# Gate and up expert weights loaded in two halves of the contraction, with several hand-off semaphores merged

A Trainium2 kernel in raw Bass, reviewed for correctness before it was run.

## The reference

~~~python
import math
import jax
import jax.numpy as jnp
from jax import lax
import numpy as np
D_MODEL = 1024
BATCH = 1
SEQ = 128
DEPTH = 1
DEC_BATCH = 1
DEC_SEQ = 256
PAST_LEN = 128
GRID_W = 64
D_SSM = 512
SSM_GROUP = 16
N_SSM_GROUPS = D_SSM // SSM_GROUP
SSM_STATE = 64
N_DIR = 2
D_GMLP = D_MODEL - D_SSM
GMLP_HEADS = 4
GMLP_HEAD_DIM = D_GMLP // GMLP_HEADS
CHUNK = 128
D_MIX = D_SSM + D_GMLP
D_IN = D_SSM + 2 * D_GMLP
N_EXPERTS = 16
N_EXPERT_GROUPS = 4
EXPERTS_PER_GROUP = N_EXPERTS // N_EXPERT_GROUPS
TOP_K = 2
D_EXPERT = 512
N_MOD = 6
EPS = 1e-6
DT_MIN = 1e-3
DT_MAX = 1e-1
kernel_name = "hybrid_s5_gmlp_grouped_moe_diffusion_step"
def _rmsnorm(x, w):
    xf = x.astype(jnp.float32)
    y = xf * lax.rsqrt(jnp.mean(xf * xf, axis=-1, keepdims=True) + EPS)
    return (y * w.astype(jnp.float32)).astype(x.dtype)
def _lin_combine(left, right):
    a_l, b_l = left
    a_r, b_r = right
    return a_r * a_l, a_r * b_l + b_r
def _scan_direction(ug, abar, bbar, cm, s0, reverse):
    L = ug.shape[1]
    bu = jnp.einsum('gnh,blgh->blgn', bbar, ug)
    first = L - 1 if reverse else 0
    last = 0 if reverse else L - 1
    bu = bu.at[:, first].add(abar[None] * s0)
    a = jnp.broadcast_to(abar, bu.shape)
    _, s = lax.associative_scan(_lin_combine, (a, bu), axis=1, reverse=reverse)
    y = jnp.real(jnp.einsum('ghn,blgn->blgh', cm, s))
    return y, s[:, last]
def _ssm_mixer(u, s0, a_re, a_im, log_dt, b_re, b_im, c_re, c_im, d, w_glu):
    bsz, L = u.shape[0], u.shape[1]
    f32 = jnp.float32
    A = lax.complex(a_re.astype(f32), a_im.astype(f32))
    dt = jnp.exp(log_dt.astype(f32))[..., None]
    abar = jnp.exp(A * dt)
    bbar = ((abar - 1.0) / A)[..., None] * lax.complex(b_re.astype(f32), b_im.astype(f32))
    cm = lax.complex(c_re.astype(f32), c_im.astype(f32))
    uf = u.astype(f32)
    ug = uf.reshape(bsz, L, N_SSM_GROUPS, SSM_GROUP).astype(jnp.complex64)
    y_f, s_f = _scan_direction(ug, abar[0], bbar[0], cm[0], s0[:, 0], False)
    y_b, s_b = _scan_direction(ug, abar[1], bbar[1], cm[1], s0[:, 1], True)
    y = (y_f + y_b).reshape(bsz, L, D_SSM) + d.astype(f32) * uf
    y = jax.nn.gelu(y)
    y = y * jax.nn.sigmoid(y @ w_glu.astype(f32))
    st = jnp.stack([s_f, s_b], axis=1)
    return y.astype(u.dtype), jnp.real(st), jnp.imag(st)
def _gmlp_mixer(u, v, ln_w, ln_b, w_s, b_s):
    bsz, L = u.shape[0], u.shape[1]
    vf = v.astype(jnp.float32)
    mu = jnp.mean(vf, axis=-1, keepdims=True)
    var = jnp.mean(jnp.square(vf - mu), axis=-1, keepdims=True)
    vn = ((vf - mu) * lax.rsqrt(var + EPS) * ln_w.astype(jnp.float32) + ln_b.astype(jnp.float32)).astype(u.dtype)
    vc = vn.reshape(bsz, L // CHUNK, CHUNK, GMLP_HEADS, GMLP_HEAD_DIM)
    s = jnp.einsum('hpq,bcqhd->bcphd', w_s, vc) + jnp.transpose(b_s)[None, None, :, :, None]
    return u * s.reshape(bsz, L, D_GMLP)
def _moe(h, router_w, router_b, w_gate, w_up, w_down):
    T = h.shape[0]
    scores = jax.nn.sigmoid((h @ router_w).astype(jnp.float32))
    sel = scores + router_b.astype(jnp.float32)
    grouped = sel.reshape(T, N_EXPERT_GROUPS, EXPERTS_PER_GROUP)
    gscore = lax.top_k(grouped, TOP_K)[0].sum(-1)
    g = jnp.argmax(gscore, axis=-1)
    in_group = jnp.take_along_axis(grouped, g[:, None, None], axis=1)[:, 0]
    _, loc = lax.top_k(in_group, TOP_K)
    expert = g[:, None] * EXPERTS_PER_GROUP + loc
    w = jnp.take_along_axis(scores, expert, axis=1)
    w = w / jnp.sum(w, axis=-1, keepdims=True)
    gates = jnp.sum(jax.nn.one_hot(expert, N_EXPERTS, dtype=jnp.float32) * w[..., None], axis=1)
    hg = jnp.einsum('td,edf->tef', h, w_gate)
    hu = jnp.einsum('td,edf->tef', h, w_up)
    act = jax.nn.silu(hg) * hu * gates[..., None].astype(h.dtype)
    return jnp.einsum('tef,efd->td', act, w_down)
def _layer(x, mod, s0, lp, router_w, router_b):
    shift1, scale1, gate1, shift2, scale2, gate2 = [m[:, None, :] for m in jnp.split(mod, N_MOD, axis=-1)]
    h = _rmsnorm(x, lp['norm1_w']) * (1.0 + scale1) + shift1
    z = h @ lp['w_in']
    u_ssm = z[..., :D_SSM]
    zg = jax.nn.gelu(z[..., D_SSM:])
    u_g, v_g = zg[..., :D_GMLP], zg[..., D_GMLP:]
    y_ssm, st_re, st_im = _ssm_mixer(u_ssm, s0, lp['a_re'], lp['a_im'], lp['log_dt'], lp['b_re'], lp['b_im'],
                                     lp['c_re'], lp['c_im'], lp['d'], lp['w_glu'])
    y_g = _gmlp_mixer(u_g, v_g, lp['ln_w'], lp['ln_b'], lp['w_s'], lp['b_s'])
    x = x + gate1 * (jnp.concatenate([y_ssm, y_g], axis=-1) @ lp['w_out'])
    h2 = _rmsnorm(x, lp['norm2_w']) * (1.0 + scale2) + shift2
    moe_out = _moe(h2.reshape(-1, D_MODEL), router_w, router_b, lp['w_gate'], lp['w_up'], lp['w_down'])
    x = x + gate2 * moe_out.reshape(x.shape)
    return x, st_re, st_im
def setup_inputs(seed: int = 0) -> dict:
    key = jax.random.key(seed)
    ks = jax.random.split(key, 32)
    f32 = jnp.float32
    nrm = lambda k, shape, s: jax.random.normal(k, shape, f32) * s
    n_idx = jnp.arange(SSM_STATE, dtype=f32)
    a_im_base = math.pi * n_idx
    return {
        "x_prompt": nrm(ks[0], (BATCH, SEQ, D_MODEL), 1.0),
        "x_sample": nrm(ks[1], (DEC_BATCH, DEC_SEQ, D_MODEL), 1.0),
        "c": nrm(ks[2], (DEC_BATCH, D_MODEL), 1.0),
        "state_ssm_re": nrm(ks[3], (DEC_BATCH, DEPTH, N_DIR, N_SSM_GROUPS, SSM_STATE), 0.1),
        "state_ssm_im": nrm(ks[4], (DEC_BATCH, DEPTH, N_DIR, N_SSM_GROUPS, SSM_STATE), 0.1),
        "c_ctx": nrm(ks[5], (D_MODEL,), 1.0),
        "norm1_w": 1.0 + nrm(ks[6], (DEPTH, D_MODEL), 0.02),
        "norm2_w": 1.0 + nrm(ks[7], (DEPTH, D_MODEL), 0.02),
        "w_mod": nrm(ks[8], (DEPTH, D_MODEL, N_MOD * D_MODEL), 0.5 * D_MODEL ** -0.5),
        "b_mod": nrm(ks[9], (DEPTH, N_MOD * D_MODEL), 0.02),
        "w_in": nrm(ks[10], (DEPTH, D_MODEL, D_IN), D_MODEL ** -0.5),
        "ssm_a_re": -0.5 + nrm(ks[11], (DEPTH, N_DIR, N_SSM_GROUPS, SSM_STATE), 0.01),
        "ssm_a_im": a_im_base + nrm(ks[12], (DEPTH, N_DIR, N_SSM_GROUPS, SSM_STATE), 0.01),
        "ssm_log_dt": jax.random.uniform(ks[13], (DEPTH, N_DIR, N_SSM_GROUPS), f32, math.log(DT_MIN), math.log(DT_MAX)),
        "ssm_b_re": nrm(ks[14], (DEPTH, N_DIR, N_SSM_GROUPS, SSM_STATE, SSM_GROUP), (0.5 / SSM_GROUP) ** 0.5),
        "ssm_b_im": nrm(ks[15], (DEPTH, N_DIR, N_SSM_GROUPS, SSM_STATE, SSM_GROUP), (0.5 / SSM_GROUP) ** 0.5),
        "ssm_c_re": nrm(ks[16], (DEPTH, N_DIR, N_SSM_GROUPS, SSM_GROUP, SSM_STATE), (0.5 / SSM_STATE) ** 0.5),
        "ssm_c_im": nrm(ks[17], (DEPTH, N_DIR, N_SSM_GROUPS, SSM_GROUP, SSM_STATE), (0.5 / SSM_STATE) ** 0.5),
        "ssm_d": nrm(ks[18], (DEPTH, D_SSM), 1.0),
        "w_glu": nrm(ks[19], (DEPTH, D_SSM, D_SSM), D_SSM ** -0.5),
        "gmlp_ln_w": 1.0 + nrm(ks[20], (DEPTH, D_GMLP), 0.02),
        "gmlp_ln_b": nrm(ks[21], (DEPTH, D_GMLP), 0.02),
        "gmlp_w_s": nrm(ks[22], (DEPTH, GMLP_HEADS, CHUNK, CHUNK), CHUNK ** -0.5),
        "gmlp_b_s": 1.0 + nrm(ks[23], (DEPTH, GMLP_HEADS, CHUNK), 0.02),
        "w_out": nrm(ks[24], (DEPTH, D_MIX, D_MODEL), D_MIX ** -0.5),
        "router_w": nrm(ks[25], (D_MODEL, N_EXPERTS), D_MODEL ** -0.5),
        "router_b": nrm(ks[26], (N_EXPERTS,), 0.01),
        "w_gate": nrm(ks[27], (DEPTH, N_EXPERTS, D_MODEL, D_EXPERT), D_MODEL ** -0.5),
        "w_up": nrm(ks[28], (DEPTH, N_EXPERTS, D_MODEL, D_EXPERT), D_MODEL ** -0.5),
        "w_down": nrm(ks[29], (DEPTH, N_EXPERTS, D_EXPERT, D_MODEL), D_EXPERT ** -0.5),
        "final_norm_w": 1.0 + nrm(ks[30], (D_MODEL,), 0.02),
    }
def reference(x_prompt, x_sample, c, state_ssm_re, state_ssm_im, c_ctx, norm1_w, norm2_w, w_mod, b_mod, w_in,
              ssm_a_re, ssm_a_im, ssm_log_dt, ssm_b_re, ssm_b_im, ssm_c_re, ssm_c_im, ssm_d, w_glu,
              gmlp_ln_w, gmlp_ln_b, gmlp_w_s, gmlp_b_s, w_out, router_w, router_b, w_gate, w_up, w_down,
              final_norm_w):
    f32 = jnp.float32
    bsz_p = x_prompt.shape[0]
    zero_state = lax.complex(jnp.zeros((bsz_p, N_DIR, N_SSM_GROUPS, SSM_STATE), f32),
                             jnp.zeros((bsz_p, N_DIR, N_SSM_GROUPS, SSM_STATE), f32))
    xp = x_prompt
    xs = x_sample
    new_re = []
    new_im = []
    for l in range(DEPTH):
        lp = {
            'norm1_w': norm1_w[l], 'norm2_w': norm2_w[l], 'w_in': w_in[l],
            'a_re': ssm_a_re[l], 'a_im': ssm_a_im[l], 'log_dt': ssm_log_dt[l],
            'b_re': ssm_b_re[l], 'b_im': ssm_b_im[l], 'c_re': ssm_c_re[l], 'c_im': ssm_c_im[l],
            'd': ssm_d[l], 'w_glu': w_glu[l], 'ln_w': gmlp_ln_w[l], 'ln_b': gmlp_ln_b[l],
            'w_s': gmlp_w_s[l], 'b_s': gmlp_b_s[l], 'w_out': w_out[l],
            'w_gate': w_gate[l], 'w_up': w_up[l], 'w_down': w_down[l],
        }
        mod_ctx = jax.nn.silu(c_ctx)[None, :] @ w_mod[l] + b_mod[l]
        xp, st_re, st_im = _layer(xp, mod_ctx, zero_state, lp, router_w, router_b)
        new_re.append(st_re)
        new_im.append(st_im)
        mod_lat = jax.nn.silu(c) @ w_mod[l] + b_mod[l]
        s0 = lax.complex(state_ssm_re[:, l].astype(f32), state_ssm_im[:, l].astype(f32))
        xs, _, _ = _layer(xs, mod_lat, s0, lp, router_w, router_b)
    y_prompt = _rmsnorm(xp, final_norm_w)
    y_sample = _rmsnorm(xs, final_norm_w)
    new_state_ssm_re = jnp.stack(new_re, axis=1)
    new_state_ssm_im = jnp.stack(new_im, axis=1)
    return (y_prompt, y_sample, new_state_ssm_re, new_state_ssm_im)
_drawn_inputs = setup_inputs
def setup_inputs(seed=0):
    import zlib
    import numpy as np
    out = dict(_drawn_inputs(seed))
    spreads = {}
    factors = {'state_ssm_re': 8.0,
     'state_ssm_im': 56.832,
     'norm1_w': 2.888,
     'ssm_a_re': 70.496,
     'ssm_c_re': 3.423,
     'ssm_c_im': 2.979,
     'gmlp_ln_w': 25.217,
     'gmlp_ln_b': 24.249,
     'gmlp_b_s': 21.552,
     'final_norm_w': 7.41,
     'norm2_w': 8.0,
     'router_b': 5.271}
    for name, (base, spread) in spreads.items():
        noise = np.random.default_rng([zlib.crc32(name.encode()), seed]).standard_normal(out[name].shape)
        drawn = base * np.exp(spread * noise) if base else spread * noise
        out[name] = jnp.asarray(drawn.astype(out[name].dtype))
    for name, factor in factors.items():
        out[name] = (out[name] * factor).astype(out[name].dtype)
    return out
~~~

## The kernel before

This version passed the check below.

Parts that the change does not touch are left out, as marked.

~~~python
from contextlib import ExitStack
import concourse.bass as bass
from concourse import mybir
F32 = mybir.dt.float32
I32 = mybir.dt.int32
U32 = mybir.dt.uint32
ALU = mybir.AluOpType
ACT = mybir.ActivationFunctionType
AX = mybir.AxisListType
P = 128
D = 1024
KD = D // P
DS = 512
NT = 3
CH = 4
NC = 97
TOK = NC * CH
T0 = [0, 132, 260]
GP = 16
Q = 2 * GP
ROWS = 98
LAT = 33
HEADS = 4
NE = 16
DE = 512
PAIRS = 2 * NT * P
HALF = 64
SORTED = PAIRS + 2 * P
READ = PAIRS + P + HALF
SETS = 3
PASSES = 6
OUT_BANK = (4, 5, 6, 7, 0, 1)
SORT_BANK = ((4, 5), (6, 7), (3, 5), (6, 7), (3, 5), (6, 7))
UNIT = 4096
EPS = 1e-6
PI = 3.141592653589793
BIG = 1.0e30
class Steps:
    def __init__(self, eng, sem):
        self.eng, self.sem, self.n = eng, sem, 0
    def __call__(self, ins):
        ins.then_inc(self.sem, 1)
        self.n += 1
        return self.n
    def settle(self, n=None):
        self.eng.wait_ge(self.sem, self.n if n is None else n)
def build(nc, io):
    ctx = ExitStack()
    with ctx:
        sems = {}
        def S(name):
            if name not in sems:
                sems[name] = ctx.enter_context(nc.semaphore(name))
            return sems[name]
        arena = ctx.enter_context(nc.sbuf_tensor("arena", [P, 9 * UNIT + 16128], F32))
        arena_base = nc.sbuf_base - (9 * UNIT + 16128) * 4
        n_i = ctx.enter_context(nc.sbuf_tensor("n_i", [P, NE], I32))
        off_i = ctx.enter_context(nc.sbuf_tensor("off_i", [P, NE], I32))
        last_i = ctx.enter_context(nc.sbuf_tensor("last_i", [P, NE], I32))
        pos_u = ctx.enter_context(nc.sbuf_tensor("pos_u", [P, 8], U32))
        wts = ctx.enter_context(nc.sbuf_tensor("wts", [P, 8], F32))
        src_u = ctx.enter_context(nc.sbuf_tensor("src_u", [P, 8], U32))
        psum = ctx.enter_context(nc.psum_tensor("psum", [P, 8, 512], F32))
# ... lines 64 to 78 left out
        F = 9 * UNIT
        X = view(F, NT, D)
        h1T = view(F + 3072, KD, TOK)
        yT = h1T
        U = view(F + 6176, GP, NC)
        L = view(F + 7728, GP, P)
# ... lines 85 to 89 left out
        BT = view(slot(7), 2, Q, 16)
# ... lines 91 to 94 left out
        CA = view(slot(3), 2, Q, P)
        BB = [view(slot(5), Q, P), view(slot(2), Q, P)]
        rawB = arena[0:64, slot(6):slot(6) + 2048]
        rawC = arena[0:64, F + 7728:F + 7728 + 2048]
        CT = view(F + 9776, 2, Q, 16)
# ... lines 100 to 103 left out
        V = view(slot(5), 2, 32, ROWS)
# ... lines 105 to 135 left out
        picked = view(slot(6), NT, 2, D)
        fnw = view(slot(1), D)
        g2halves = view(slot(1) + 1024, 2, 512)
        late_y = view(slot(2), 2, 2, 512)
        onehots = view(slot(8) + 2048, 2, NT, P)
        late_T = view(F + 14080, 2, NT, P)
        count_row = view(F + 14848, HALF)
        def expert_weights(j):
            b = (3, 0, 6)[j]
            return view(slot(b), 2, KD, DE), view(slot(b + 2), 4, D)
# ... lines 146 to 196 left out
        hsd = nc.dram_tensor("sorted_tokens", (SORTED, D), F32, kind="Internal").ap()
        modd = nc.dram_tensor("modulation_rows", (6, 2, D), F32, kind="Internal").ap()
        ysd = nc.dram_tensor("sorted_outputs", (SORTED, D), F32, kind="Internal").ap()
        w_mod = io["w_mod"][0].rearrange("(k p) n -> p k n", p=P)
        w_in = io["w_in"][0].rearrange("(k p) n -> p k n", p=P)
        w_out = io["w_out"][0].rearrange("(k p) n -> p k n", p=P)
        wg = io["w_gate"][0].rearrange("e (p k) n -> p e k n", p=P)
        wu = io["w_up"][0].rearrange("e (p k) n -> p e k n", p=P)
        wd = io["w_down"][0].rearrange("e (k p) n -> p e k n", p=P)
        def mod_rows(i):
# ... lines 207 to 255 left out
        LAST = NE - 1
        block = ctx.enter_context(nc.Block())
        @block.sync
        def _(sp):
            def prologue_unit(i):
                n = 2 if i < 4 else KD
                sp.dma_start(view(slot(place[i]), n, UNIT // n), units[i][2]).then_inc(unit_sem(i)[0], 16)
            for i in range(2):
                sp.dma_start(dtr[32 * i:32 * i + 32, 0:2],
                             io["ssm_log_dt"][0].rearrange("d (g t) -> (d g) t", t=2)).then_inc(S("dt_in"), 16)
            for i, name in enumerate(("ssm_b_re", "ssm_b_im")):
                sp.dma_start(rawB[32 * i:32 * i + 32, :],
                             io[name][0].rearrange("d (g t) n h -> (d g) (t n h)", t=2)).then_inc(S("b_in"), 16)
            prologue_unit(0)
            prologue_unit(1)
            for i, name in enumerate(("ssm_c_re", "ssm_c_im")):
                sp.dma_start(rawC[32 * i:32 * i + 32, :],
                             io[name][0].rearrange("d (g t) h n -> (d g) (t h n)", t=2)).then_inc(S("c_in"), 16)
# ... lines 274 to 284 left out
            sp.wait_ge(S("put"), 16)
            sp.dma_start(lnw, io["gmlp_ln_w"][0].partition_broadcast(P)).then_inc(S("ln_in"), 16)
            sp.dma_start(lnb, io["gmlp_ln_b"][0].partition_broadcast(P)).then_inc(S("ln_in"), 16)
            sp.dma_start(bsr, io["gmlp_b_s"][0].partition_broadcast(P)).then_inc(S("ln_in"), 16)
            sp.wait_ge(S("lk_ready"), 1)
            sp.dma_start(wsraw, io["gmlp_w_s"][0].rearrange("h p q -> p h q")).then_inc(S("ws_in"), 16)
            sp.wait_ge(S("v_ready"), 16)
            prologue_unit(7)
            prologue_unit(8)
            for i in (9, 10, 11, 12, 14):
                sp.wait_ge(S("unit_used"), {9: 7, 10: 8, 11: 9, 12: 10, 14: 11}[i])
                prologue_unit(i)
            sp.wait_ge(S("lat_states"), 1)
            sp.dma_start(wglu, io["w_glu"][0].rearrange("(k p) n -> p k n", p=P)).then_inc(S("wglu_in"), 16)
            for h in range(2):
                sp.wait_ge(S("unit_used"), 12 + h)
                sp.dma_start(wout[h], w_out[:, :, h * 512:h * 512 + 512]).then_inc(S("wout_in"), 16)
            def load_gate_up(j, e):
                gu = expert_weights(j)[0]
                for i, w in enumerate((wg, wu)):
                    sp.dma_start(gu[:, i], w[:, e, :, :]).then_inc(S(f"gu_in{j}"), 16)
            def load_down(j, e):
                sp.dma_start(expert_weights(j)[1], wd[:, e, :, :]).then_inc(S(f"dn_in{j}"), 16)
            def reload(j, e):
                sp.wait_ge(S("gated"), (e - 2) * PASSES)
                load_gate_up(j, e)
                sp.wait_ge(S("downed"), (e - 2) * PASSES + 1)
                load_down(j, e)
            sp.wait_ge(S("y_ready"), 4)
            sp.wait_ge(S("fin_done"), 1)
            load_gate_up(0, 0)
            load_down(0, 0)
            sp.wait_ge(S("unit_used"), 15)
            load_gate_up(1, 1)
            sp.wait_ge(S("yt_done"), 4)
            sp.wait_ge(S("modd_in5"), 32)
            load_down(1, 1)
            sp.wait_ge(S("tok_sent"), 16 * 6)
            for t in range(6):
                sp.dma_start(hsr[:, t, :], hsd[t * P:(t + 1) * P, :]).then_inc(S(f"hs_in{t}"), 16)
            sp.wait_ge(S("first_ready"), 1)
            sp.wait_ge(S("onehots_done"), 1)
            sp.wait_ge(S("pad_sent"), 48)
            sp.dma_start(expert_weights(2)[0][:, 0], wg[:, 2, :, :]).then_inc(S("gu_in2"), 16)
            sp.wait_ge(S("hs_ready"), 12)
            sp.dma_start(expert_weights(2)[0][:, 1], wu[:, 2, :, :]).then_inc(S("gu_in2"), 16)
            load_down(2, 2)
            for e in range(SETS, NE):
                reload(e % SETS, e)
            sp.wait_ge(S("downed"), 14 * PASSES + 1)
            sp.dma_start(g2rows.rearrange("p a b -> p (a b)"),
                         modd[5].rearrange("s d -> (s d)").partition_broadcast(P)).then_inc(S("g2_in"), 16)
            for h in range(2):
                sp.dma_start(g2halves[HALF * h:HALF * h + HALF],
                             modd[5][:, h * 512:h * 512 + 512].partition_broadcast(HALF)).then_inc(S("g2_in"), 16)
            sp.dma_start(fnw, io["final_norm_w"].partition_broadcast(P)).then_inc(S("fnw_in"), 16)
            sp.wait_ge(S("states_copied"), 1)
            for ri, name in enumerate(("out_re", "out_im")):
                dst = io[name].rearrange("a b d (g t) n -> (a b d g) (t n)", t=2)
                sp.dma_start(dst, statesT[32 * ri:32 * ri + 32, :]).then_inc(S("out_done"), 16)
            for t in range(NT):
                sp.wait_ge(S("final_done"), t + 1)
                dst = io["out_p"][0] if t == 0 else io["out_s"][0, (t - 1) * P:t * P, :]
                sp.dma_start(dst, X[:, t, :]).then_inc(S("out_done"), 16)
            sp.wait_ge(S("out_done"), 16 * 5)
        @block.tensor
        def _(pe):
            mm, tr = nc.tensor.matmul, nc.tensor.transpose
            pe.wait_ge(S("ident_ready"), 1)
            pe.wait_ge(S("a_in"), 2 * 16)
            tr(bank[6][:, 0:64], arow[0:64, :], ident[0:64, 0:64])
            pe.wait_ge(S("adt_done"), 1)
            tr(bank[6][:, 128:192], adrow[0:64, :], ident[0:64, 0:64]).then_inc(S("acol_ready"), 1)
            pe.wait_ge(S("cond_in"), 2 * 16)
# ... lines 359 to 433 left out
            for n in range(16):
                if n >= 4:
                    pe.wait_ge(S("bt_copied_a") if n % 2 == 0 else S("bt_copied_v"), n // 2 - 1)
                for j in range(4):
                    ri, q = divmod(4 * n + j, Q)
# ... lines 439 to 446 left out
            for n in range(16):
                if n >= 4:
                    pe.wait_ge(S("v_copied_a") if n % 2 == 0 else S("v_copied_v"), n // 2 - 1)
                for ri in range(2):
                    for j in range(2):
# ... lines 452 to 460 left out
            def drive_in(ri, q):
                return Bbd[:, q, :] if ri == 0 else BB[1][:, q, (96, 0)[q // GP]:(128, 32)[q // GP]]
            for s in range(4):
                def kernel_out(g, lo, hi):
# ... lines 465 to 472 left out
                for d in range(2):
                    for ri in range(2):
                        for g in range(4):
                            q = d * GP + 4 * s + g
                            mm(kernel_out(g, 96, 128), drive_in(ri, q), Cbd[:, ri, q, :],
                               start=(d == 0 and ri == 0), stop=False)
                for g in range(4):
                    last = mm(kernel_out(g, 96, 128), ident[0:32, 0:32], diagD[0:32, 4 * s + g, :],
# ... lines 481 to 483 left out
            for c in range(4):
                if c >= 2:
                    pe.wait_ge(S("ug_done"), c - 1)
                last = z_columns(w, c, bank[4 + c % 2][:, 0:TOK])
                last.then_inc(S("zu_ready") if c < 3 else S("unit_used"), 1)
            def later_modulation(a, z):
                for i in range(a, z):
# ... lines 491 to 498 left out
            for t in range(NT):
# ... lines 500 to 502 left out
                for k in range(KD):
                    last = mm(bank[b][:, :], h1T[:, k, T0[t]:T0[t] + P], w[:, k, :],
                              start=(k == 0), stop=(k == KD - 1))
                last.then_inc(S("zv_ready") if t < 2 else S("unit_used"), 1)
            later_modulation(9, 13)
            pe.wait_ge(S("ws_in"), 16)
# ... lines 509 to 515 left out
            for b in range(4):
                for c in range(4):
# ... lines 518 to 522 left out
                    for d in range(2):
                        for ri in range(2):
                            for g in range(2):
                                last = mm(out[g], CA[:, ri, d * GP + gp, halves[g]],
                                          V[:, d, ri * GP + gp, d:d + NC],
                                          start=False, stop=(d == 1 and ri == 1))
                last.then_inc(S("y_ready"), 1)
            pe.wait_ge(S("ws_copied"), 1)
# ... lines 531 to 590 left out
            mm(bank[3][:, NE:NT * NE + NE + 1], ones[:, :], before, start=False, stop=True).then_inc(S("ranks_ready"), 1)
            def sorted_columns(t):
                pe.wait_ge(S(f"hs_in{t}"), 16)
                for h in range(2):
                    if t >= 2:
                        pe.wait_ge(S("hs_copied_a") if h == 0 else S("hs_copied_v"), t - 1)
                    for kk in range(4):
                        k = 4 * h + kk
                        last = tr(bank[SORT_BANK[t][h]][:, kk * P:(kk + 1) * P],
                                  hsr[:, t, :].rearrange("p (q k) -> p k q", k=KD)[:, k, :], ident[:, :])
                    last.then_inc(S("hs_ready"), 1)
            pe.wait_ge(S("exp_done"), 1)
            def gate_up(j, at, fresh, side=0):
                gu = expert_weights(j)[0]
                pe.wait_ge(S("x_staged"), at + 1)
                if fresh is not None:
                    pe.wait_ge(S(f"gu_in{j}"), fresh * 32)
                for k in range(KD):
                    for t in range(2):
                        last = mm(bank[0][HALF * t:HALF * t + HALF, :], xs[:, side, k, :],
                                  gu[:, :, k, t * 256:t * 256 + 256], start=(k == 0), stop=(k == KD - 1))
                last.then_inc(S("gated"), 1)
            def down(j, fresh, turned, evacuated):
                dn = expert_weights(j)[1]
                pe.wait_ge(S(f"dn_in{j}"), fresh * 16)
                pe.wait_ge(S("evacuated"), evacuated + 1)
                pe.wait_ge(S("turned"), turned + 1)
                for s in range(2):
                    for t in range(2):
                        for h in range(2):
                            last = mm(bank[4][HALF * h:HALF * h + HALF, :],
                                      hiddenT[:, s * P + t * HALF:s * P + t * HALF + HALF],
                                      dn[:, 2 * t + s, h * 512:h * 512 + 512],
                                      start=(s == 0 and t == 0), stop=(s == 1 and t == 1))
                last.then_inc(S("downed"), 1)
            def transposes(at):
                pe.wait_ge(S("multiplied"), at + 1)
# ... lines 628 to 637 left out
            def expert_rest(j, e, use):
                n = pe.value_load(n_i[0:1, bass.ds(e, 1)], min_val=0, max_val=NT * P)
                with pe.If(n > HALF):
                    gate_up(j, turn(1, e), None, 1)
                    down(j, use + 1, turn(1, e), turn(0, e))
                    transposes(turn(1, e))
                    with pe.If(n > P):
                        gate_up(j, turn(2, e), None)
                        down(j, use + 1, turn(2, e), turn(1, e))
                        transposes(turn(2, e))
                        with pe.If(n > P + HALF):
                            with pe.Fori(3, PASSES) as q:
                                gate_up(j, q + turn(0, e), None)
                                down(j, use + 1, q + turn(0, e), q + turn(0, e) + -1)
                                transposes(q + turn(0, e))
                        with pe.Else():
                            skipped(e, 3)
                    with pe.Else():
                        skipped(e, 2)
                with pe.Else():
                    skipped(e, 1)
            pe.sem_inc(S("downed"), 1)
            pe.wait_ge(S("placed"), 1)
            for t in range(NT):
                for b in range(2):
                    for h in range(2):
                        k = 4 * h + 2 * b
                        last = mm(bank[2 + 3 * b][HALF * h:HALF * h + HALF, 0:256], places[:, t, :],
                                  h2[:, t, :].rearrange("p (q k) -> p k q", k=KD)[:, k:k + 2, :],
                                  start=(t == 0), stop=(t == NT - 1))
            last.then_inc(S("first_ready"), 1)
            pe.wait_ge(S("first_held"), 2)
            for kk in range(4):
                last = tr(bank[1 - kk // 2][:, kk % 2 * P:kk % 2 * P + P], first_rows[:, kk * P:kk * P + P], ident[:, :])
            last.then_inc(S("first_sorted"), 1)
            pe.wait_ge(S("first_staged"), 1)
            gate_up(0, 0, 1)
            sorted_columns(0)
            pe.wait_ge(S("onehots_done"), 1)
            for i in range(2 * NT):
                last = tr(bank[1 + 2 * (i // 4)][:, (i % 4) * P:(i % 4) * P + P], onehots[:, i // NT, i % NT, :],
                          ident[:, :])
            last.then_inc(S("late_ready"), 1)
            transposes(0)
            pe.wait_ge(S("late_copied"), 2)
            for t in range(1, 6):
                sorted_columns(t)
            pe.wait_ge(S("int_done"), 1)
            pe.wait_ge(S("hs_copied_a"), 6)
            pe.wait_ge(S("hs_copied_v"), 6)
            with pe.Fori(0, 5) as i:
                for j in range(SETS):
                    e = i * SETS + j
                    expert_rest(j, e, i)
                    gate_up((j + 1) % SETS, turn(0, e + 1), i + (j + 1) // SETS + 1)
                    down(j, i + 1, turn(PASSES, e), turn(PASSES - 1, e))
                    transposes(turn(0, e + 1))
            expert_rest(0, LAST, 5)
            down(0, 6, turn(PASSES, LAST), turn(PASSES - 1, LAST))
            pe.wait_ge(S("late_copied"), 2)
            for t in range(NT):
# ... lines 699 to 706 left out
        def _(act):
            A = nc.scalar.activation
            a = Steps(act, S("act_own"))
            for i, name in enumerate(("ssm_a_re", "ssm_a_im")):
                act.dma_start(arow[32 * i:32 * i + 32, :],
                              io[name][0].rearrange("d (g t) n -> (d g) (t n)", t=2)).then_inc(S("a_in"), 16)
# ... lines 713 to 715 left out
            for t in range(NT):
                src = io["x_prompt"][0] if t == 0 else io["x_sample"][0, (t - 1) * P:t * P, :]
                act.dma_start(X[:, t, :], src).then_inc(S("x_in"), 16)
            for r0, src in ((16, io["norm1_w"][0].rearrange("(k p) -> k p", p=P)),
# ... lines 720 to 738 left out
            def put(i):
# ... lines 740 to 742 left out
                if i < 8:
                    o, t = divmod(i, 4)
                    out, sign = BB[o][:, :, 32 * t:32 * t + 32], 0
                else:
                    t, o = divmod(i - 8, 2)
                    out, sign = CA[:, o, :, 32 * t:32 * t + 32], o
# ... lines 749 to 803 left out
            for c in range(4):
                act.wait_ge(S("zu_ready") if c < 3 else S("unit_used"), c + 1 if c < 3 else 7)
                A(ugT[:, c, :], bank[4 + c % 2][:, 0:TOK], ACT.Gelu_apprx_tanh).then_inc(S("ug_done"), 1)
                if c == 0:
                    kernel_row(2)
                    kernel_row(3).then_inc(S("l_gathered"), 1)
            def row_half(i):
                m = (2, 4, 3, 5)[i // 2]
                c = i // 2 * D + (i % 2) * 512 if i < 6 else 2 * D
                act.wait_ge(S("mrow_ready"), i + 2)
                b = i % 2 if i < 6 else 4
                for t in range(4):
                    last = A(mrow[:, c + t * P:c + t * P + P], bank[b][32 * t:32 * t + 2, 0:P], ACT.Copy)
# ... lines 817 to 825 left out
            for t in range(NT):
                act.wait_ge(S("zv_ready") if t < 2 else S("unit_used"), t + 1 if t < 2 else 10)
                if t == 1:
                    act.wait_ge(S("modd_in5"), 16)
# ... lines 830 to 848 left out
            act.dma_start(g1rows.rearrange("p a b -> p (a b)"),
                          modd[2].rearrange("s d -> (s d)").partition_broadcast(P)).then_inc(S("g1_in"), 16)
            for c in range(4):
                act.wait_ge(S("glu_ready"), c + 1)
# ... lines 853 to 855 left out
            act.wait_ge(S("yt_done"), 4)
            for i, m in enumerate((4, 3)):
                act.wait_ge(S(f"modd_in{m}"), 16)
                act.dma_start(abrows[:, i].rearrange("p a b -> p (a b)"),
                              modd[m].rearrange("s d -> (s d)").partition_broadcast(P)).then_inc(S("ab_in"), 16)
                if i == 0:
                    act.dma_start(n2rows, io["norm2_w"][0].partition_broadcast(P)).then_inc(S("ab_in"), 16)
            A(warm[:, 1:2], epsc[:, :], ACT.Sqrt)
            def square(t):
# ... lines 865 to 872 left out
                    act.wait_ge(S("wo_ready"), 6)
                t, h = divmod(n, 2)
                A(h2T[:, 4 * h:4 * h + 4, t * P:(t + 1) * P],
                  bank[(2, 4, 2)[t] + h][:, :].rearrange("p (a b) -> p a b", a=4),
                  ACT.Copy).then_inc(S("h2t_copied"), 1)
            square(0)
            square(1)
            h2_copy(0)
            h2_copy(1)
            square(2)
            h2_copy(2)
            h2_copy(3)
            h2_copy(4)
            act.wait_ge(S("logits_ready"), 1)
            A(r1.rearrange("p a b -> p (a b)"), bank[7][:, 0:NT * NE], ACT.Exp, scale=-1.0).then_inc(S("exp_done"), 1)
            A(warm[:, 0:1], epsc[:, :], ACT.Silu)
            act.wait_ge(S("first_ready"), 1)
            A(first_rows[:, 0:256], bank[2][:, 0:256], ACT.Copy).then_inc(S("first_held"), 1)
            act.wait_ge(S("first_sorted"), 1)
            A(xs[:, 0].rearrange("p (h k) j -> p h k j", h=2)[:, :, 0:2, :],
              bank[1][:, 0:256].rearrange("p (k h j) -> p h k j", k=2, h=2), ACT.Copy).then_inc(S("first_staged"), 1)
            def gate(at):
                act.wait_ge(S("gated"), at + 1)
                A(sg[:, :], bank[0][:, 0:256], ACT.Silu).then_inc(S("silued"), 1)
            def sorted_copy(t):
                act.wait_ge(S("hs_ready"), 2 * t + 1)
                A(hTs[:, 0:4, t * P:(t + 1) * P], bank[SORT_BANK[t][0]][:, :].rearrange("p (a b) -> p a b", a=4),
                  ACT.Copy).then_inc(S("hs_copied_a"), 1)
            gate(0)
            sorted_copy(0)
            act.wait_ge(S("late_ready"), 1)
            for i in range(2):
                n = 4 - 2 * i
                A(late_T.rearrange("p a t c -> p (a t c)")[:, 512 * i:512 * i + n * P], bank[1 + 2 * i][:, 0:n * P],
                  ACT.Copy).then_inc(S("late_copied"), 1)
            for t in range(1, 6):
                sorted_copy(t)
            act.wait_ge(S("int_done"), 1)
            act.sem_inc(S("evacuated"), 1)
            act.sem_inc(S("written"), 32)
            act.wait_ge(S("pad_sent"), 48)
            def evacuate(y, downed, before, row):
                act.wait_ge(S("downed"), downed + 1)
                A(ystage[:, y, :], bank[4][:, :], ACT.Copy).then_inc(S("evacuated"), 1)
                act.wait_ge(S("evacuated"), before + 2)
                act.wait_ge(S("written"), before * 32 + 32)
                for h in range(2):
                    act.dma_start(ysd[bass.ds(row, HALF), h * 512:h * 512 + 512],
                                  ystage[HALF * h:HALF * h + HALF, y, :]).then_inc(S("written"), 16)
# ... lines 922 to 966 left out
            def hold(q):
                act.wait_ge(S("downed"), turn(q, LAST) + 2)
                if q == 0:
                    act.wait_ge(S("written"), 32 * (turn(0, LAST) + 1))
                else:
                    act.wait_ge(S("late_written"), 32 * q)
                A(ystage[:, 0, :], bank[4][:, :], ACT.Copy).then_inc(S("evacuated"), 1)
# ... lines 974 to 1033 left out
        def _(dve):
            V_ = nc.vector
# ... lines 1036 to 1052 left out
            v(ts(k, adi, 1.0 / (2 * PI), 12582912.0, ALU.mult, ALU.add))
            v(ts(k, k, -12582912.0, None, ALU.add))
            v(stt(r, k, -6.28125, adi, ALU.mult, ALU.add))
            v(stt(r, k, -(2 * PI - 6.28125), r, ALU.mult, ALU.add))
            v(ts(rq, r, PI / 2, None, ALU.add))
            v(ts(k, rq, PI, -2 * PI, ALU.is_gt, ALU.mult))
            v(tt(rq, rq, k, ALU.add))
# ... lines 1060 to 1270 left out
            dve.wait_ge(S("tri_done"), 2)
            v(ts(r1.rearrange(flat), r1.rearrange(flat), 1.0, None, ALU.add))
            v(V_.reciprocal(sig.rearrange(flat), r1.rearrange(flat)))
            v(tt(sel, sig, rbrow[:, :].unsqueeze(1).broadcast_to([P, NT, NE]), ALU.add))
# ... lines 1275 to 1312 left out
            for t in range(NT):
                d(ts(places[:, t, :], count_row, spot[:, t:t + 1], None, ALU.is_equal))
            d.settle()
            for t in range(NT):
# ... lines 1317 to 1319 left out
            d(cp(off_i[:, :], off))
            d(ts(r2[:, 0, :], cnt, float(HALF), None, ALU.is_gt))
            d(ts(r2[:, 1, :], cnt, float(P), None, ALU.is_gt))
            v(ts(r2[:, 2, :], cnt, float(P + HALF), 3.0, ALU.is_gt, ALU.mult))
            v(tt(r2[:, 0, :], r2[:, 0, :], r2[:, 1, :], ALU.add))
# ... lines 1325 to 1361 left out
                        stage_x(s1 + P)
                        turn_over(turn(2, e))
                        multiply(turn(2, e))
                        with dve.If(n > P + HALF):
                            s2 = dve.value_load(off_i[0:1, bass.ds(e, 1)], min_val=0, max_val=PAIRS - P - HALF)
                            for q in range(3, PASSES):
                                stage_x(s2 + q * HALF)
                                turn_over(turn(q, e))
                                multiply(turn(q, e))
                        with dve.Else():
                            skipped(e, 3)
                    with dve.Else():
                        skipped(e, 2)
                with dve.Else():
                    skipped(e, 1)
            dve.sem_inc(S("turned"), 1)
            dve.wait_ge(S("first_ready"), 1)
            cp(first_rows[:, 256:512], bank[5][:, 0:256]).then_inc(S("first_held"), 1)
            dve.wait_ge(S("first_sorted"), 1)
            cp(xs[:, 0].rearrange("p (h k) j -> p h k j", h=2)[:, :, 2:4, :],
               bank[0][:, 0:256].rearrange("p (k h j) -> p h k j", k=2, h=2)).then_inc(S("x_staged"), 1)
            pos, start, from_held = g1.rearrange(flat)[:, 0:6], r2[:, 1, LAST:LAST + 1], r2[:, 0, 0:1]
            held_w, last_w, held_at = (g.rearrange(flat)[:, 0:6] for g in (g2, g3, g4))
            last_at = sel[:, 2, 0:6]
            v(stt(from_held, start, -float(HALF), off[:, LAST:LAST + 1], ALU.add, ALU.max))
            d(ts(held_at, pos, from_held, None, ALU.subtract))
            v(ts(held_w, pos, from_held, None, ALU.is_ge))
            d(ts(last_w, pos, start, None, ALU.is_ge))
            v(stt(mk[:, 0, 0:6], held_w, float(PAIRS), pos, ALU.mult, ALU.max))
            d(cp(src_u[:, 0:6], mk[:, 0, 0:6]))
            d(tt(held_w, held_w, wts[:, 0:6], ALU.mult))
            v(tt(last_w, last_w, wts[:, 0:6], ALU.mult))
            d(ts(last_at, pos, start, None, ALU.subtract))
            d(tt(wts[:, 0:6], wts[:, 0:6], held_w, ALU.subtract))
            v(tt(held_w, held_w, last_w, ALU.subtract))
            dve.wait_ge(S("tri_done"), 3)
            counts = count_row.unsqueeze(1).broadcast_to([P, 2, HALF])
# ... lines 1399 to 1442 left out
            with dve.If(n > HALF):
                turn_over(turn(1, LAST))
                with dve.If(n > P):
# ... lines 1446 to 1458 left out
                    turn_over(turn(PASSES, LAST))
                    dve.wait_ge(S("g2_in"), 48)
                    join(0)
                    join(1)
                with dve.Else():
                    dve.wait_ge(S("g2_in"), 48)
                    join(0)
                    multiply(turn(1, LAST))
# ... lines 1467 to 1469 left out
            with dve.Else():
                skip_last(1)
                turn_over(turn(PASSES, LAST))
                dve.wait_ge(S("g2_in"), 48)
                join(0)
                join(1)
            dve.wait_ge(S("g2_in"), 48)
            dve.wait_ge(S("evacuated"), turn(PASSES, LAST))
            for g in range(2):
                tt(late_y[:, 0, g, :], ystage[:, 0, :], g2halves[:, g, :], ALU.mult).then_inc(S("held_scaled"), 1)
            dve.wait_ge(S("downed"), turn(PASSES, LAST) + 1)
            for g in range(2):
                tt(late_y[:, 1, g, :], bank[4][:, :], g2halves[:, g, :], ALU.mult).then_inc(S("last_scaled"), 1)
            for t in range(NT):
                dve.wait_ge(S("late_added"), t + 1)
                if t < 2:
                    dve.wait_ge(S("join_step"), 3 * t + 3)
                else:
                    dve.wait_ge(S("joined"), 1)
                x2 = X[:, t, :].rearrange("p (h c) -> p h c", h=2)
                tt(x2, x2, late_bank(t), ALU.add).then_inc(S("x2_done"), 1)
            dve.wait_ge(S("fnw_in"), 16)
            for t in range(NT):
                dve.wait_ge(S("root3_done"), t + 1)
                v(V_.reciprocal(st[:, 6 + t:7 + t], st[:, 3 + t:4 + t]))
                stt(X[:, t, :], X[:, t, :], st[:, 6 + t:7 + t], fnw[:, :], ALU.mult,
                    ALU.mult).then_inc(S("final_done"), 1)
        @block.gpsimd
        def _(pool):
            G = nc.gpsimd
            p = Steps(pool, S("pool_own"))
            def w(ins):
                p(ins)
                p.settle()
            w(G.memset(ident[:, :], 0.0))
            G.affine_select(out=ident[:, :], in_=ident[:, :], compare_op=ALU.not_equal, fill=1.0, base=0,
                            pattern=[[-1, P]], channel_multiplier=1).then_inc(S("ident_ready"), 1)
            for i, name in enumerate(("state_ssm_re", "state_ssm_im")):
                pool.dma_start(srow[32 * i:32 * i + 32, :],
                               io[name][0, 0].rearrange("d (g t) n -> (d g) (t n)", t=2)).then_inc(S("d_in"), 16)
# ... lines 1510 to 1526 left out
            for o in range(2):
                for g in range(2):
                    c = 2 * o + g
                    p(G.tensor_scalar(Cbd[:, o, :, 16 * g:16 * g + 16], CT[:, o], side[:, c:c + 1], None, ALU.mult))
            p.settle()
            pool.sem_inc(S("diag_done"), 1)
# ... lines 1533 to 1544 left out
            pool.dma_start(router_w, io["router_w"].rearrange("(k p) n -> p k n", p=P)).then_inc(S("rw_in"), 16)
            pool.dma_start(rbrow, io["router_b"].partition_broadcast(P)).then_inc(S("rw_in"), 16)
            p(G.memset(ones[:, :], 1.0))
            w(G.memset(tri[:, :], 1.0))
# ... lines 1549 to 1553 left out
            pool.wait_ge(S("ab_in"), 48)
            w(G.tensor_scalar(abrows[:, 0], abrows[:, 0], 1.0, None, ALU.add))
            G.tensor_tensor(abrows[:, 0], abrows[:, 0], n2rows[:, :].unsqueeze(1).broadcast_to([P, 2, D]),
                            ALU.mult).then_inc(S("a2_done"), 1)
# ... lines 1558 to 1568 left out
            for k in range(2):
                for t in range(NT):
                    pool.indirect_dma_start(
                        out=hsd, out_offset=bass.IndirectOffsetOnAxis(ap=pos_u[:, 3 * k + t:3 * k + t + 1], axis=0),
                        in_=h2[:, t, :], in_offset=None).then_inc(S("tok_sent"), 16)
            G.memset(hTs[:, :, PAIRS:READ], 0.0).then_inc(S("pad_done"), 1)
            pool.wait_ge(S("written"), 32 * (turn(0, LAST) + 1))
            pool.wait_ge(S("late_written"), 32 * 4)
            for t in range(NT):
                for k in range(2):
                    pool.indirect_dma_start(
                        out=picked[:, t, k, :], out_offset=None, in_=ysd,
                        in_offset=bass.IndirectOffsetOnAxis(ap=src_u[:, 3 * k + t:3 * k + t + 1], axis=0)
                    ).then_inc(S(f"picked_in{t}"), 16)
            pool.wait_ge(S("weighed"), 4)
            pool.wait_ge(S("g2_in"), 48)
            w(G.tensor_tensor(picked[:, 2, 0, :], picked[:, 2, 0, :], picked[:, 2, 1, :], ALU.add))
            w(G.tensor_tensor(picked[:, 2, 0, :], picked[:, 2, 0, :], g2rows[:, 1, :], ALU.mult))
            G.tensor_tensor(X[:, 2, :], X[:, 2, :], picked[:, 2, 0, :], ALU.add).then_inc(S("joined"), 1)
IN_NAMES = ["x_prompt", "x_sample", "c", "state_ssm_re", "state_ssm_im", "c_ctx", "norm1_w", "norm2_w", "w_mod",
            "b_mod", "w_in", "ssm_a_re", "ssm_a_im", "ssm_log_dt", "ssm_b_re", "ssm_b_im", "ssm_c_re", "ssm_c_im",
            "ssm_d", "w_glu", "gmlp_ln_w", "gmlp_ln_b", "gmlp_w_s", "gmlp_b_s", "w_out", "router_w", "router_b",
            "w_gate", "w_up", "w_down", "final_norm_w"]
OUTS = [("out_p", (1, 128, 1024)), ("out_s", (1, 256, 1024)), ("out_re", (1, 1, 2, 32, 64)),
        ("out_im", (1, 1, 2, 32, 64))]
def kernel(**inputs):
# ... lines 1595 to 1599 left out
    for name in IN_NAMES:
        a = np.ascontiguousarray(inputs[name])
        arrays[f"in_{name}"] = a
        io[name] = nc.dram_tensor(f"in_{name}", a.shape, mybir.dt.from_np(a.dtype), kind="ExternalInput").ap()
    for name, shape in OUTS:
        io[name] = nc.dram_tensor(name, shape, F32, kind="ExternalOutput").ap()
# ... lines 1606 to 1609 left out
~~~

## The change

The gate and up weights of each expert arrive as two k-halves, so that the PE can start an expert's first matmuls once the first half has landed and wait for the rest only at `k == KD // 2`. A second semaphore per weight set, `gu_rest{j}`, tracks the second half. To keep the number of semaphores unchanged, `first_sorted` and `late_ready` become later counts of `first_ready`, and the final norm weight's load counts on `g2_in`.

~~~diff
--- before.py
+++ after.py
@@ -300,10 +300,12 @@
                 sp.wait_ge(S("unit_used"), 12 + h)
                 sp.dma_start(wout[h], w_out[:, :, h * 512:h * 512 + 512]).then_inc(S("wout_in"), 16)
             def load_gate_up(j, e):
                 gu = expert_weights(j)[0]
-                for i, w in enumerate((wg, wu)):
-                    sp.dma_start(gu[:, i], w[:, e, :, :]).then_inc(S(f"gu_in{j}"), 16)
+                for k in (0, KD // 2):
+                    for i, w in enumerate((wg, wu)):
+                        sp.dma_start(gu[:, i, k:k + KD // 2], w[:, e, k:k + KD // 2, :]).then_inc(
+                            S(f"gu_in{j}" if k == 0 else f"gu_rest{j}"), 16)
             def load_down(j, e):
                 sp.dma_start(expert_weights(j)[1], wd[:, e, :, :]).then_inc(S(f"dn_in{j}"), 16)
             def reload(j, e):
                 sp.wait_ge(S("gated"), (e - 2) * PASSES)
@@ -324,11 +326,14 @@
                 sp.dma_start(hsr[:, t, :], hsd[t * P:(t + 1) * P, :]).then_inc(S(f"hs_in{t}"), 16)
             sp.wait_ge(S("first_ready"), 1)
             sp.wait_ge(S("onehots_done"), 1)
             sp.wait_ge(S("pad_sent"), 48)
-            sp.dma_start(expert_weights(2)[0][:, 0], wg[:, 2, :, :]).then_inc(S("gu_in2"), 16)
+            third = expert_weights(2)[0]
+            for k, sem in ((0, "gu_in2"), (KD // 2, "gu_rest2")):
+                sp.dma_start(third[:, 0, k:k + KD // 2], wg[:, 2, k:k + KD // 2, :]).then_inc(S(sem), 16)
             sp.wait_ge(S("hs_ready"), 12)
-            sp.dma_start(expert_weights(2)[0][:, 1], wu[:, 2, :, :]).then_inc(S("gu_in2"), 16)
+            for k, sem in ((0, "gu_in2"), (KD // 2, "gu_rest2")):
+                sp.dma_start(third[:, 1, k:k + KD // 2], wu[:, 2, k:k + KD // 2, :]).then_inc(S(sem), 16)
             load_down(2, 2)
             for e in range(SETS, NE):
                 reload(e % SETS, e)
             sp.wait_ge(S("downed"), 14 * PASSES + 1)
@@ -336,9 +341,9 @@
                          modd[5].rearrange("s d -> (s d)").partition_broadcast(P)).then_inc(S("g2_in"), 16)
             for h in range(2):
                 sp.dma_start(g2halves[HALF * h:HALF * h + HALF],
                              modd[5][:, h * 512:h * 512 + 512].partition_broadcast(HALF)).then_inc(S("g2_in"), 16)
-            sp.dma_start(fnw, io["final_norm_w"].partition_broadcast(P)).then_inc(S("fnw_in"), 16)
+            sp.dma_start(fnw, io["final_norm_w"].partition_broadcast(P)).then_inc(S("g2_in"), 16)
             sp.wait_ge(S("states_copied"), 1)
             for ri, name in enumerate(("out_re", "out_im")):
                 dst = io[name].rearrange("a b d (g t) n -> (a b d g) (t n)", t=2)
                 sp.dma_start(dst, statesT[32 * ri:32 * ri + 32, :]).then_inc(S("out_done"), 16)
@@ -605,8 +610,10 @@
                 pe.wait_ge(S("x_staged"), at + 1)
                 if fresh is not None:
                     pe.wait_ge(S(f"gu_in{j}"), fresh * 32)
                 for k in range(KD):
+                    if k == KD // 2 and fresh is not None:
+                        pe.wait_ge(S(f"gu_rest{j}"), fresh * 32)
                     for t in range(2):
                         last = mm(bank[0][HALF * t:HALF * t + HALF, :], xs[:, side, k, :],
                                   gu[:, :, k, t * 256:t * 256 + 256], start=(k == 0), stop=(k == KD - 1))
                 last.then_inc(S("gated"), 1)
@@ -668,17 +675,17 @@
             last.then_inc(S("first_ready"), 1)
             pe.wait_ge(S("first_held"), 2)
             for kk in range(4):
                 last = tr(bank[1 - kk // 2][:, kk % 2 * P:kk % 2 * P + P], first_rows[:, kk * P:kk * P + P], ident[:, :])
-            last.then_inc(S("first_sorted"), 1)
+            last.then_inc(S("first_ready"), 1)
             pe.wait_ge(S("first_staged"), 1)
             gate_up(0, 0, 1)
             sorted_columns(0)
             pe.wait_ge(S("onehots_done"), 1)
             for i in range(2 * NT):
                 last = tr(bank[1 + 2 * (i // 4)][:, (i % 4) * P:(i % 4) * P + P], onehots[:, i // NT, i % NT, :],
                           ident[:, :])
-            last.then_inc(S("late_ready"), 1)
+            last.then_inc(S("first_ready"), 1)
             transposes(0)
             pe.wait_ge(S("late_copied"), 2)
             for t in range(1, 6):
                 sorted_columns(t)
@@ -887,9 +894,9 @@
             A(r1.rearrange("p a b -> p (a b)"), bank[7][:, 0:NT * NE], ACT.Exp, scale=-1.0).then_inc(S("exp_done"), 1)
             A(warm[:, 0:1], epsc[:, :], ACT.Silu)
             act.wait_ge(S("first_ready"), 1)
             A(first_rows[:, 0:256], bank[2][:, 0:256], ACT.Copy).then_inc(S("first_held"), 1)
-            act.wait_ge(S("first_sorted"), 1)
+            act.wait_ge(S("first_ready"), 2)
             A(xs[:, 0].rearrange("p (h k) j -> p h k j", h=2)[:, :, 0:2, :],
               bank[1][:, 0:256].rearrange("p (k h j) -> p h k j", k=2, h=2), ACT.Copy).then_inc(S("first_staged"), 1)
             def gate(at):
                 act.wait_ge(S("gated"), at + 1)
@@ -899,9 +906,9 @@
                 A(hTs[:, 0:4, t * P:(t + 1) * P], bank[SORT_BANK[t][0]][:, :].rearrange("p (a b) -> p a b", a=4),
                   ACT.Copy).then_inc(S("hs_copied_a"), 1)
             gate(0)
             sorted_copy(0)
-            act.wait_ge(S("late_ready"), 1)
+            act.wait_ge(S("first_ready"), 3)
             for i in range(2):
                 n = 4 - 2 * i
                 A(late_T.rearrange("p a t c -> p (a t c)")[:, 512 * i:512 * i + n * P], bank[1 + 2 * i][:, 0:n * P],
                   ACT.Copy).then_inc(S("late_copied"), 1)
@@ -1376,9 +1383,9 @@
                     skipped(e, 1)
             dve.sem_inc(S("turned"), 1)
             dve.wait_ge(S("first_ready"), 1)
             cp(first_rows[:, 256:512], bank[5][:, 0:256]).then_inc(S("first_held"), 1)
-            dve.wait_ge(S("first_sorted"), 1)
+            dve.wait_ge(S("first_ready"), 2)
             cp(xs[:, 0].rearrange("p (h k) j -> p h k j", h=2)[:, :, 2:4, :],
                bank[0][:, 0:256].rearrange("p (k h j) -> p h k j", k=2, h=2)).then_inc(S("x_staged"), 1)
             pos, start, from_held = g1.rearrange(flat)[:, 0:6], r2[:, 1, LAST:LAST + 1], r2[:, 0, 0:1]
             held_w, last_w, held_at = (g.rearrange(flat)[:, 0:6] for g in (g2, g3, g4))
@@ -1487,9 +1494,9 @@
                 else:
                     dve.wait_ge(S("joined"), 1)
                 x2 = X[:, t, :].rearrange("p (h c) -> p h c", h=2)
                 tt(x2, x2, late_bank(t), ALU.add).then_inc(S("x2_done"), 1)
-            dve.wait_ge(S("fnw_in"), 16)
+            dve.wait_ge(S("g2_in"), 64)
             for t in range(NT):
                 dve.wait_ge(S("root3_done"), t + 1)
                 v(V_.reciprocal(st[:, 6 + t:7 + t], st[:, 3 + t:4 + t]))
                 stt(X[:, t, :], X[:, t, :], st[:, 6 + t:7 + t], fnw[:, :], ALU.mult,
~~~

## The check

The check is the build for the chip, then a run in the instruction-level simulator with its race detector on. The run must end, and the outputs must be finite and agree with the reference within bounds. The ways it can end:

A. it passes
B. a data race: two accesses to the same memory (SBUF, PSUM or DRAM) that nothing orders, a PSUM bank conflict among them
C. a semaphore race: a wait that different increments can meet, or an increment or clear that is not ordered with a wait and can change what the wait sees
D. deadlock or hang: instructions wait on each other for ever, whether the build finds the cycle, the simulator stops, or the run times out
E. NaN or inf turns up in an output or on the way
F. wrong values: finite, but they differ from the reference by more than the check allows
G. a read of memory that was never written or still holds another tile's data, or an access out of bounds
H. the build refuses the kernel: no space, an operand or instruction that the hardware rules do not allow, or a check of the builder such as low-precision accumulation
I. the chip stops the program with an error

## The review, before the run

**Split weight loads.** `load_gate_up` now issues four DMAs. The k = 0 halves of `wg` and `wu` add 32 to `gu_in{j}`, and the k = 4 halves add 32 to `gu_rest{j}`. The hand-written load of expert 2 gives the same totals, 16 + 16 on each semaphore.

The PE waits for `fresh * 32` on `gu_in{j}` before k = 0 and for `fresh * 32` on `gu_rest{j}` before k = 4. Each wait needs every DMA issued so far on its semaphore. A reload of set j is issued only after `sp.wait_ge(S("gated"), (e - 2) * PASSES)`. That count includes all passes of expert e - 3, whose first `gate_up` has already passed both waits. No later load can fill an earlier count.

The `fresh is None` calls in `expert_rest` reuse weights that the same expert's first pass already waited for. Safe.

**Shapes and space.** `gu[:, i, k:k + KD // 2]` and `w[:, e, k:k + KD // 2, :]` are both [128, 4, 512]. The two halves are disjoint and together cover the former destination. For set 2, slot 6 and slot 7 are still written behind the same waits as before. Safe.

**PSUM group.** The new wait sits between accumulating matmuls. `start` and `stop` still depend only on k, and no other matmul enters bank 0 in between. Safe.

**`first_ready` as a three-step count.** All three increments come from the PE, in program order: placement matmuls (1), transposes of `first_rows` (2), one-hot transposes (3). The PE waits for `first_held` 2 between the first two and for `first_staged` between the last two. ACT waits for 1, 2 and 3, DVE for 1 and 2, SP for 1. Each threshold has one set of increments that can meet it, and no wait moves ahead of its producer. No cycle appears.

**Semaphore budget.** Three are added (`gu_rest0..2`) and three removed (`first_sorted`, `late_ready`, `fnw_in`). The build should see no new pressure.

**`g2_in`, the place that deserves the least trust.** SP issues four DMAs with no wait between them:
- `g2rows`, +16
- `g2halves`, first 64 partitions, +16
- `g2halves`, second 64 partitions, +16
- `fnw`, now `.then_inc(S("g2_in"), 16)`

The total is 64. The final-norm wait was raised to `dve.wait_ge(S("g2_in"), 64)`, which is right for `fnw`. The older consumers still use 48: `pool.wait_ge(S("g2_in"), 48)` before the multiply by `g2rows[:, 1, :]`, and `dve.wait_ge(S("g2_in"), 48)` before `join(0)` and before the `g2halves` multiplies.

Before the change, 48 was the full total and meant all three gate loads had landed. Now any three of the four DMAs add up to it, for instance `g2rows` + one half + `fnw` = 48. Partial engine increments can mix in the same way.

Issue from one queue does not close this. The Trainium skill's page "DMA: Bandwidth & Descriptors" says that completion is not FIFO per issuing engine, and that two in-flight DMAs on one semaphore can fill each other's count. Nothing holds `fnw` back until the consumers have passed 48: the next SP wait, on `states_copied`, comes after the `fnw` issue.

The rest of the kernel avoids this pattern, with separate `hs_in{t}` and `picked_in{t}` semaphores and full-total waits such as `ab_in` 48 and `tok_sent` 96. A detector that checks which increments can meet a wait should reject the 48 waits. The missing order on `g2rows` and `g2halves` is also a data race underneath, but the ambiguous wait is the direct fault.

**Numerics.** The order of accumulation and all operands are unchanged. If the DMAs happen to land in order, the values match the earlier version.

Chances: A 8%, B 8%, C 79%, D 2%, E 0.5%, F 1%, G 0.5%, H 1%, I 0%.

Forecast: C

## The result

The version failed with a semaphore race.

~~~text
SemaphoreRace: DVE (I-4652) waits for semaphore $146 g2_in >= 48, which can be met by SP (I-220) (incremented it to 16), SP (I-221) (incremented it to 32), SP (I-222) (incremented it to 48) and also by SP (I-221) (incremented it to 32), SP (I-222) (incremented it to 48), SP (I-223) (incremented it to 64): on hardware the wait may pass after either.
~~~

## Why

**The fault.** The change moves the last load of a run of four onto a semaphore that other consumers still read at its old total:

`sp.dma_start(fnw, io["final_norm_w"].partition_broadcast(P)).then_inc(S("g2_in"), 16)`

In the printed code only SP increments `g2_in`, by four DMAs issued one after another with no wait between them. In code order they match the message:

- I-220: `g2rows`, to 16
- I-221: the first 64 partitions of `g2halves`, to 32
- I-222: the last 64 partitions of `g2halves`, to 48
- I-223: `fnw`, to 64

**The arithmetic.** Before the change `g2_in` ended at 48. `dve.wait_ge(S("g2_in"), 48)` then needed every increment the semaphore would ever get, and could be met in only one way.

After the change the total is 64 and each DMA gives 16, so any three of the four reach 48. The tool names two such sets: I-220, I-221 and I-222, which is what the wait is meant to mean, and I-221, I-222 and I-223. The second set leaves out `g2rows`. By the same sum, `g2rows`, one half and `fnw` also make 48.

The new wait for `fnw`, `dve.wait_ge(S("g2_in"), 64)`, is sound because 64 is the full total. The faulty waits are the ones the change left alone: the DVE waits for 48 before the calls of `join` and before the `g2halves` multiplies, and `pool.wait_ge(S("g2_in"), 48)` before the multiply by `g2rows[:, 1, :]`. Nothing delays I-223 until those waits have passed, since SP's next wait, on `states_copied`, comes after it.

**The repair.** No repair is shown. The smallest one the evidence supports is to undo this one merge: give `fnw` back `S("fnw_in")` and restore `dve.wait_ge(S("fnw_in"), 16)`. Then 48 is again the full total of `g2_in`, as in the version that passed. This cures the fault, because a passed wait again proves that all three gate loads have landed. Not run. It leaves one more semaphore than that version had, and whether there is room is not shown.

Another way is to raise every wait on `g2_in` from 48 to 64, on DVE and on the Pool engine. No semaphore is added, and no cycle arises, because SP issues `fnw` without waiting for any of those consumers. The gate consumers would then wait for the `fnw` load too. Not run.

**What has nothing to do with it.** The message does not concern the split of the gate and up loads, the `gu_rest{j}` waits, or the use of `first_ready` as a count of three.

**What is not settled.** The message does not say which of the DVE waits for 48 is I-4652. The run reports one race, so it does not prove the rest of the change clean. The Pool wait has the same ambiguity by the arithmetic, but no message shown names it.

## On a chip

It can do harm on a chip: the Trainium skill's page "DMA: Bandwidth & Descriptors" says that completion is not FIFO per issuing engine and reports stale reads on trn2 when DMAs in flight shared a semaphore, so DVE or the Pool engine could multiply by a `g2rows` or `g2halves` that has not fully landed. The code issues these loads after `sp.wait_ge(S("downed"), 14 * PASSES + 1)` and uses them around the last expert, so there may often be enough time for all of them to land; how often it would go wrong is not shown.

## The review in hindsight

The review was right, in cause and in letter. The deciding step was to compare the new total of `g2_in`, 64, with the consumers outside the diff: "The older consumers still use 48". It then closed the usual escape, issue order on one queue, by the rule that DMAs need not complete in the order of issue, and noted that SP has no wait between the other three loads and the `fnw` load.

Its example set was `g2rows`, one half and `fnw`; the tool reported both halves and `fnw`. Both are three of the same four DMAs, so the difference does not matter.

It also separated the sound merge from the faulty one. The counts of `first_ready` come from PE instructions with waits between them, while those of `g2_in` come from DMAs in flight together. No real flaw shows.

## What to carry to other kernels

When a producer is moved onto an existing semaphore, recount the semaphore's total and check every old wait on it, also those the diff does not touch. A wait for less than the total of several DMAs in flight together does not say which of them have landed. For each wait on a semaphore that several DMAs share, check whether it asks for everything that may have been issued on it by then, and if it does not, what keeps the later DMA from being issued before the earlier ones have landed.
